# A change to a kernel

A Trainium2 kernel in raw Bass. Each change is traced through the code before it is run; then its result is given, and at the end why.

## The inputs

From the reference program:

~~~python
D_MODEL = 1024
BATCH = 1
SEQ = 512
DEPTH = 2
N_MIXERS = 2
N_SSM_LAYERS = (DEPTH + 1) // 2
N_ATT_LAYERS = DEPTH // 2
SSM_WIDTH = D_MODEL // 2
SSM_CH = 16
SSM_GROUPS = SSM_WIDTH // SSM_CH
SSM_STATE = 64
DT_MIN, DT_MAX = 1e-3, 1e-1
HEAD_DIM = 64
N_HEADS = D_MODEL // HEAD_DIM
N_KV_HEADS = N_HEADS // 4
KV_GROUP = N_HEADS // N_KV_HEADS
IDX_HEADS = max(4, D_MODEL // 128)
IDX_DIM = 64
TOPK_MAX = 256
Q_BLOCK = 128
ROPE_THETA = 10000.0
ATT_SPLITS = (N_HEADS * HEAD_DIM, N_KV_HEADS * HEAD_DIM, N_KV_HEADS * HEAD_DIM,
              IDX_HEADS * IDX_DIM, IDX_DIM, IDX_HEADS)
ATT_IN_COLS = sum(ATT_SPLITS)
D_FF = 4 * D_MODEL
NORM_EPS = 1e-6
DEPTH_2 = 1
GRID_W = 64
CTX_LEN = 256
A_HEADS = 8
A_KV_HEADS = 2
A_GROUP = A_HEADS // A_KV_HEADS
A_WIDTH = A_HEADS * HEAD_DIM
B_HEADS = 4
B_V_DIM = 2 * HEAD_DIM
B_WIDTH = B_HEADS * B_V_DIM
N_BRANCH = 2
A_Q_COLS = A_HEADS * HEAD_DIM
A_KV_COLS = A_KV_HEADS * HEAD_DIM
B_QK_COLS = B_HEADS * 2 * HEAD_DIM
def setup_inputs(seed=0):
    out = dict(first_inputs(seed))
    for name, value in second_inputs(seed + 1).items():
        if name != "x":
            out[name + "_2"] = value
    return out
def setup_inputs(seed=0):
    import zlib
    import numpy as np
    out = dict(_drawn_inputs(seed))
    spreads = {}
    factors = {'ssm_lam_re': 8.0,
     'ctx_2': 5.786,
     'b_ada_2': 4.837,
     'norm_attn_2': 8.0,
     'q_norm_a_2': 8.0,
     'k_norm_a_2': 8.0,
     'q_norm_b_2': 8.0,
     'k_norm_b_2': 8.0,
     'lambda_q1_2': 8.0,
     'lambda_k1_2': 8.0,
     'lambda_q2_2': 8.0,
     'lambda_k2_2': 8.0,
     'subln_b_2': 8.0,
     'norm_mlp_2': 4.029,
     'router_b_2': 8.0,
     'b_gate_2': 8.0,
     'b_up_2': 8.0,
     'b_down_2': 46.318}
    for name, (base, spread) in spreads.items():
        noise = np.random.default_rng([zlib.crc32(name.encode()), seed]).standard_normal(out[name].shape)
        drawn = base * np.exp(spread * noise) if base else spread * noise
        out[name] = __import__('jax').numpy.asarray(drawn.astype(out[name].dtype))
    for name, factor in factors.items():
        out[name] = (out[name] * factor).astype(out[name].dtype)
    return out
~~~

## The kernel

This version passes the check below. Parts that the changes do not touch are left out, as marked.

~~~python
from contextlib import ExitStack
import numpy as np
import concourse.bass as bass
from concourse import mybir
F32 = mybir.dt.float32
F32R = mybir.dt.float32r
I32 = mybir.dt.int32
U32 = mybir.dt.uint32
ALU = mybir.AluOpType
ACT = mybir.ActivationFunctionType
AX = mybir.AxisListType
P = 128
D = 1024
DT = D // P
S = 512
ST = S // P
CTX = 256
CT = CTX // P
NB = 512
NSLOT = 3
CHUNK = 8 * NB
# ... lines 22 to 26 left out
HD = 64
NH = 16
NKV = 4
IH = 8
TOPK = 128
EPS = 1e-6
AH = 8
BH = 4
KEYS = S + CTX
KT2 = KEYS // P
# ... lines 37 to 39 left out
NK = 4
# ... lines 41 to 82 left out
        self.sem, self.n = sem, 0
# ... lines 84 to 105 left out
class Kernel:
# ... lines 107 to 112 left out
        def sb_both(name, width, parts=1):
# ... lines 114 to 120 left out
        operand, (self.operand_r,) = sb_both("operand", DT * KEYS + 2 * D)
        self.operand = operand[:, :]
        self.turned = operand[:, 0:DT * KEYS].rearrange("p (k s) -> p k s", k=DT)
# ... lines 124 to 126 left out
        self.arena, self.arena_r = sb_both("arena", 9 * CHUNK, 9)
        self.ring = self.arena[:, 0:NSLOT * CHUNK].rearrange("p (n c) -> p n c", n=NSLOT)
        self.work = self.arena[:, (NSLOT + 1) * CHUNK:9 * CHUNK]
        self.small, (self.small_r,) = sb_both("small", 2304)
# ... lines 131 to 138 left out
        self.turned_flat = self.turned.rearrange("p k s -> p (k s)")
# ... lines 140 to 143 left out
        self.psum = ctx.enter_context(nc.psum_tensor("banks", [P, 8, NB], F32))
        self.loaded = [self.sem(f"weights_in_slot{i}") for i in range(NSLOT)]
    def sem(self, name):
        self.stage_sems.append(self.nc.alloc_semaphore(name=name))
        return self.stage_sems[-1]
    def col(self, name, i=0, n=None):
        at, width = COLS[name]
        return self.cols[:, at + i:at + (i + n if n else width)]
    def cst(self, name):
        at, width = CONST[name]
        return self.const[:, at:at + width]
# ... lines 155 to 166 left out
        at = slice((m % 2) * PIECE, (m % 2 + 1) * PIECE)
# ... lines 168 to 179 left out
    def parts(self, n, m, tiles):
# ... lines 181 to 202 left out
def norm_turned(k, tag, src, tiles, at, scale, shift=None, split=False, ahead=None):
    nc = k.nc
    rows = k.work[:, 16384:16384 + ST * D].rearrange("p (t d) -> p t d", t=ST)
# ... lines 206 to 209 left out
    with nc.Block() as block:
        @block.scalar
        def _(act):
# ... lines 213 to 218 left out
            for d in range(DT if split else 0):
                act.wait_ge(transposed, d + 1)
                nc.scalar.activation(k.x_high[:, d, :], k.psum[:, d, :], ACT.Identity,
                                     scale=scale[:, d:d + 1]).then_inc(placed_act, 1)
            for d in range(1, 1 if split else DT, 2):
                act.wait_ge(transposed, d + 1)
                nc.scalar.activation(k.turned[:, d, at:at + n], k.psum[:, d, 0:n], ACT.Identity,
                                     scale=scale[:, d:d + 1],
                                     bias=shift[:, d:d + 1] if shift is not None else 0.0)
# ... lines 228 to 257 left out
                    i = nc.tensor.transpose(k.psum[:, d, t * P:(t + 1) * P], rows[:, t, d * P:(d + 1) * P], k.cst("ident"))
# ... lines 259 to 261 left out
def project_residual(k, tag, chunk0, chunks, lhs, row, normed):
# ... lines 263 to 268 left out
    row_in, high, low, used, product, squares, mean_ready, root_ready, rstd_ready, scaled, added = (k.sem(f"{tag}_{n}") for n in names)
    pieces = 2 * chunks
    banks = lambda t: k.psum[:, 2 * t:2 * t + 2, :].rearrange("p b s -> p (b s)")
# ... lines 272 to 350 left out
    high, low, used, product, clipped, squared = (k.sem(f"{tag}_{n}") for n in names)
# ... lines 352 to 404 left out
def ssm_parameters(k):
# ... lines 406 to 417 left out
    with nc.Block() as block:
# ... lines 419 to 487 left out
        def _(pe):
# ... lines 489 to 494 left out
            for part in range(2):
                pe.wait_ge(bbar_ready, part + 1)
                flat = bbar[:, part].rearrange("p j c -> p (j c)")
                for i in range(WT):
                    t = nc.tensor.transpose(k.psum[:, 4 + part, i * P:(i + 1) * P], flat[:, i * P:(i + 1) * P], k.cst("ident"))
# ... lines 500 to 573 left out
def ssm_scan(k):
# ... lines 575 to 587 left out
    with nc.Block() as block:
# ... lines 589 to 619 left out
        def _(pool):
            for s in range(NJ + 2):
                if s < NJ:
                    re, im = input_bufs(s)
                    _, _, z_in, spare = bufs(s)
# ... lines 625 to 631 left out
                    nc.gpsimd.tensor_tensor(z_in, z_in, spare, ALU.subtract).then_inc(zin_im, 1)
# ... lines 633 to 639 left out
        def _(dve):
            V = nc.vector
            for s in range(NJ + 2):
                if s < NJ:
                    re, im = input_bufs(s)
                    z_in, spare, _, _ = bufs(s)
# ... lines 646 to 649 left out
                    V.tensor_tensor(spare, sin[:, s, :], im, ALU.mult).then_inc(in_dve, 1)
                    dve.wait_ge(in_dve, s + 1)
                    V.tensor_tensor(z_in, z_in, spare, ALU.add).then_inc(zin_re, 1)
# ... lines 653 to 671 left out
def ssm_gate(k):
    nc = k.nc
    y, z, gate, gated = (k.work[:, 2048 * i:2048 * (i + 1)].rearrange("p (n s) -> p n s", n=WT) for i in range(4))
    summed, gelu, product, opened = (k.sem(f"ssm_{n}") for n in ("summed", "gelu", "glu_product", "glu_opened"))
# ... lines 676 to 708 left out
HUGE = 3e38
# ... lines 710 to 724 left out
def attention_project(k, a):
# ... lines 726 to 728 left out
    units = [(c, t) for c in range(5) for t in range(ST)]
    tiles = {0: 4, 1: 4, 2: NKV, 3: 4, 4: 1}
    place = {0: ("q", 0), 1: ("q", 4), 2: ("k", 0), 3: ("qi", 0), 4: ("ki", 0)}
    names = ("high", "low", "used", "product", "staged", "turned", "placed", "rope")
    high, low, used, product, staged, turned, placed, chain = (k.sem(f"att_{n}") for n in names)
# ... lines 734 to 736 left out
        slot, at = (first + m // 2) % NSLOT, slice((m % 2) * PIECE, (m % 2 + 1) * PIECE) if m < 8 else slice(0, DT * 72)
        return k.ring[:, slot, at], k.arena_r[slot][:, at], k.arena_r[NSLOT][:, (m % 2) * PIECE:(m % 2) * PIECE + at.stop - at.start]
    with nc.Block() as block:
# ... lines 740 to 745 left out
        def _(pe):
            def turn(n):
                c, t = units[n]
                pe.wait_ge(staged, n + 1)
                if n >= 2:
                    pe.wait_ge(placed, n - 1)
                for f in range(tiles[c]):
                    i = nc.tensor.transpose(k.psum[:, 4 + n % 2, f * P:(f + 1) * P],
                                            a["staged"][:, n % 2, f * P:(f + 1) * P], k.cst("ident"))
                i.then_inc(turned, 1)
# ... lines 756 to 785 left out
        def _(act):
            def split_high(m):
                chunk = first + m // 2
                act.wait_ge(k.loaded[chunk % NSLOT], 16 * (chunk // NSLOT + 1))
# ... lines 790 to 792 left out
                nc.scalar.activation(w_high, raw, ACT.Copy).then_inc(high, 1)
            split_high(1)
            for n, (c, t) in enumerate(units):
# ... lines 796 to 799 left out
                act.wait_ge(turned, n + 1)
                m = tiles[c]
                nc.scalar.activation(a[name][:, f0:f0 + m, t * P:(t + 1) * P],
                                     k.psum[:, 4 + n % 2, 0:m * P].rearrange("p (f s) -> p f s", f=m), ACT.Copy,
                                     scale=HD ** -0.5 if name == "q" else 1.0).then_inc(placed, 1)
        @block.vector
        def _(dve):
# ... lines 807 to 827 left out
            for n, (c, t) in enumerate(units):
# ... lines 829 to 834 left out
                if n >= 2:
                    dve.wait_ge(turned, n - 1)
# ... lines 837 to 852 left out
def attention_select(k, a):
    nc = k.nc
    units = [(i, h) for i in range(1, ST) for h in range(IH)]
    relu = k.turned_flat[:, 0:2048].rearrange("p (b s) -> p b s", b=4)
    score = k.turned_flat[:, 2048:2048 + 3 * S].rearrange("p (t s) -> p t s", t=3)
    best = k.small[:, 0:24].rearrange("p (t c) -> p t c", t=3)
    product, clipped, summed, causal, chain = (k.sem(f"idx_{n}") for n in ("product", "clipped", "summed", "causal", "chain"))
    with nc.Block() as block:
        @block.tensor
        def _(pe):
            for n, (i, h) in enumerate(units):
                r, keys = HD * (h % 2), (i + 1) * P
                if n >= 4:
                    pe.wait_ge(clipped, n - 3)
                nc.tensor.matmul(k.psum[:, n % 4, 0:keys], a["qi"][r:r + HD, h // 2, i * P:(i + 1) * P],
                                 a["ki"][r:r + HD, 0, 0:keys], start=True, stop=True).then_inc(product, 1)
        @block.scalar
        def _(act):
            for n, (i, h) in enumerate(units):
# ... lines 872 to 877 left out
        def _(pool):
            nc.gpsimd.memset(a["bias"][:, 0, 0:P], 0.0).then_inc(causal, 1)
            pool.wait_ge(causal, 1)
            nc.gpsimd.affine_select(out=a["bias"][:, 0, 0:P], in_=a["bias"][:, 0, 0:P], pattern=[[-1, P]],
                                    compare_op=ALU.is_ge, fill=NEG, base=0, channel_multiplier=1).then_inc(causal, 1)
            for i in range(1, ST):
                pool.wait_ge(summed, IH * i)
                own = score[:, i - 1, i * P:(i + 1) * P]
# ... lines 886 to 888 left out
        def _(dve):
            own, V = Count(chain), nc.vector
            for i in range(1, ST):
                keys = (i + 1) * P
                for h in range(IH):
                    n = (i - 1) * IH + h
                    s = score[:, i - 1, 0:keys]
                    dve.wait_ge(clipped, n + 1)
                    w = a["wi"][:, i, h:h + 1]
                    if h == 0:
                        j = V.tensor_scalar(s, relu[:, n % 4, 0:keys], w, None, ALU.mult)
                    else:
                        dve.wait_ge(summed, n)
                        j = V.scalar_tensor_tensor(out=s, in0=relu[:, n % 4, 0:keys], scalar=w, in1=s,
                                                   op0=ALU.mult, op1=ALU.add)
                    j.then_inc(summed, 1)
            dve.wait_ge(causal, 1 + ST)
            later = range(1, ST)
            s = {i: score[:, i - 1, 0:(i + 1) * P] for i in later}
            found, taken = {}, {}
            for r in range(TOPK // 8):
                for i in later:
                    if r:
                        dve.wait_ge(own.sem, taken[i])
                    found[i] = own.by(V.max(best[:, i - 1, :], s[i]))
                for i in later:
                    dve.wait_ge(own.sem, found[i])
                    taken[i] = own.by(V.match_replace(s[i], best[:, i - 1, :], s[i], TAKEN))
            for i in later:
                dve.wait_ge(own.sem, taken[i])
                V.tensor_scalar(a["bias"][:, i, 0:(i + 1) * P], s[i], TAKEN, NEG, ALU.not_equal, ALU.mult)
# ... lines 920 to 1016 stand in the diff
    b = {}
    def take(name, at, tiles, width):
        b[name] = w[:, at:at + tiles * width].rearrange("p (f s) -> p f s", f=tiles)
        return at + tiles * width
    at = take("qa", 0, 4, S)
    at = take("ka", at, 2, KEYS)
    at = take("qb", at, BH, S)
    at = take("kb", at, BH, KEYS)
    at = take("va", at, KT2, P)
    at = take("vb", at, KT2, BH * P)
    b["free"] = w[:, at:16384]
    at = take("ya", 16384, 4, S)
    at = take("yb", at, BH, S)
    return b
@stage
def modulation(k):
    nc = k.nc
    m = k.mod[:, :].rearrange("p (m d w) -> p m d w", m=N_MOD, w=2)
    scale = k.affine[:, :].rearrange("p (n d) -> p n d", n=6)
    diag = k.work[:, 0:2 * D].rearrange("p (g d) -> p g d", g=2)
    chain, prods, sums, exps, diags, rows = (k.sem(f"mod_{n}") for n in ("chain", "prods", "sums", "exps", "diags", "rows"))
    lam_prod, lam_exp = k.stat[:, 0:2], k.stat[:, 2:4]
    context = k.work[:, 2 * D:2 * D + CT * D].rearrange("p (t d) -> p t d", t=CT)
    context_in = k.sem("context_in")
    with nc.Block() as block:
        @block.sync
        def _(sp):
            sp.dma_start(context, k.io["ctx"].rearrange("(t p) d -> p t d", p=P)).then_inc(context_in, 16)
            sp.dma_start(k.head_gains, k.io["rows"][8, 0:4 * HD].partition_broadcast(P)).then_inc(context_in, 16)
            sp.wait_ge(context_in, 32)
        @block.vector
        def _(dve):
# ... lines 1049 to 1052 left out
            for g, mod in enumerate((2, 5)):
                for d in range(DT):
                    V.tensor_scalar(diag[:, g, d * P:(d + 1) * P], k.cst("ident"), m[:, mod, d, 0:1], None,
                                    ALU.mult).then_inc(diags, 1)
            for n, (base, sh, sc, w) in enumerate((("norm_attn", 0, 1, 0), ("norm_attn", 0, 1, 1), ("norm_mlp", 3, 4, 0))):
                V.tensor_copy(scale[:, 2 * n + 1], m[:, sh, :, w])
                own.then_wait(dve, V.tensor_scalar(scale[:, 2 * n], m[:, sc, :, w], 1.0, None, ALU.add))
                own.then_wait(dve, V.tensor_tensor(scale[:, 2 * n], scale[:, 2 * n], k.col(base), ALU.mult))
# ... lines 1061 to 1063 left out
            for n in range(4):
                dve.wait_ge(rows, n + 1)
                V.tensor_copy(k.gate_rows[:, n * NB:(n + 1) * NB], k.psum[:, n, :])
        @block.tensor
        def _(pe):
            pe.wait_ge(prods, 1)
            nc.tensor.matmul(k.psum[:, 4, 0:2], k.cst("ones"), lam_prod, start=True, stop=True).then_inc(sums, 1)
            for g in range(2):
                for half in range(2):
                    pe.wait_ge(diags, DT * g + 4 * half + 4)
                    nc.tensor.matmul(k.psum[:, 2 * g + half, :], k.cst("ones"), diag[:, g, half * NB:(half + 1) * NB],
                                     start=True, stop=True).then_inc(rows, 1)
        @block.scalar
        def _(act):
            act.wait_ge(sums, 1)
            nc.scalar.activation(lam_exp, k.psum[:, 4, 0:2], ACT.Exp).then_inc(exps, 1)
    return context
@stage
def blend_project(k, b):
    nc = k.nc
    first = FIRST["qa"]
    units = ([("qa", t) for t in range(ST)] + [("kva", t) for t in range(ST + CT)] + [("qb", t) for t in range(ST)]
# ... lines 1086 to 1090 left out
    free = b["free"][:, 0:3584].rearrange("p (n c) -> p n c", n=7)
# ... lines 1092 to 1097 left out
    small = late[:, 2, 0:96].rearrange("p (n c) -> p n c", c=8)
# ... lines 1099 to 1102 left out
    product, copied, squared, meaned, rooted, staged_s, turned, placed, chain, v_copied = (k.sem(f"blend_{n}") for n in names)
# ... lines 1104 to 1106 left out
    with nc.Block() as block:
# ... lines 1108 to 1113 left out
        def _(pe):
            for n in range(len(units) + 2):
# ... lines 1116 to 1126 left out
                if 0 <= m < M:
                    c, t = units[m]
                    pe.wait_ge(staged_s, m + 1)
                    if m >= 2:
                        pe.wait_ge(placed, m - 1)
# ... lines 1132 to 1134 left out
                    i.then_inc(turned, 1)
        @block.scalar
        def _(act):
            for n in range(len(units) + 3):
                if n < len(units):
# ... lines 1140 to 1142 left out
                    if c == "vb":
                        nc.scalar.activation(b["vb"][:, t, :], ps, ACT.Copy).then_inc(copied, 1)
                    else:
# ... lines 1146 to 1148 left out
                        nc.scalar.activation(raw[n % 2][:, 0:wd], ps[:, 0:wd], ACT.Copy).then_inc(copied, 1)
# ... lines 1150 to 1155 left out
                if 0 <= m < M:
                    c, t = units[m]
                    tiles = 2 if c == "kva" else 4
                    act.wait_ge(turned, m + 1)
                    dst = b["ka" if c == "kva" else c]
                    nc.scalar.activation(dst[:, :, token0(t):token0(t) + P],
                                         k.psum[:, 4 + m % 2, 0:tiles * P].rearrange("p (f s) -> p f s", f=tiles),
                                         ACT.Copy, scale=HD ** -0.5 if c[0] == "q" else 1.0).then_inc(placed, 1)
        @block.vector
        def _(dve):
# ... lines 1166 to 1168 left out
            for m in range(M + 1):
                if m < M:
                    c, t = units[m]
                    heads = 2 if c == "kva" else 8
                    dve.wait_ge(squared, m + 1)
                    own.then_wait(dve, V.tensor_reduce(ssq[m % 2][:, 0:heads], heads_of(squares[m % 2], heads), AX.X, ALU.add))
# ... lines 1175 to 1179 left out
                c, t = units[n]
# ... lines 1181 to 1184 left out
                own.then_wait(dve, V.reciprocal(r, root[n % 2][:, 0:heads]))
# ... lines 1186 to 1189 left out
                if c == "kva":
                    V.tensor_copy(b["va"][:, t, :], raw[n % 2][:, P:2 * P])
                if n >= 2:
                    dve.wait_ge(turned, n - 1)
# ... lines 1194 to 1200 left out
                else:
                    own.then_wait(dve, V.tensor_tensor(y, y, gain, ALU.mult))
                    yp = y.rearrange("p h (c two) -> p h c two", two=2)
                    a1 = heads_of(m1, heads).rearrange("p h (c two) -> p h c two", two=2)
                    a2 = heads_of(m2, heads).rearrange("p h (c two) -> p h c two", two=2)
                    op = o.rearrange("p h (c two) -> p h c two", two=2)
                    half = [P, heads, HD // 2]
                    cos = rope[:, 0, t, :].unsqueeze(1).broadcast_to(half)
                    sin = rope[:, 1, t, :].unsqueeze(1).broadcast_to(half)
                    V.tensor_tensor(a1[:, :, :, 0], yp[:, :, :, 0], cos, ALU.mult)
                    V.tensor_tensor(a1[:, :, :, 1], yp[:, :, :, 1], cos, ALU.mult)
                    V.tensor_tensor(a2[:, :, :, 0], yp[:, :, :, 1], sin, ALU.mult)
                    own.then_wait(dve, V.tensor_tensor(a2[:, :, :, 1], yp[:, :, :, 0], sin, ALU.mult))
                    V.tensor_tensor(op[:, :, :, 0], a1[:, :, :, 0], a2[:, :, :, 0], ALU.subtract)
                    j = V.tensor_tensor(op[:, :, :, 1], a1[:, :, :, 1], a2[:, :, :, 1], ALU.add)
                    if c == "kva":
                        own.then_wait(dve, j)
                    else:
                        j.then_inc(staged_s, 1)
                if c == "kva":
                    V.tensor_copy(out[:, 0:4 * HD].rearrange("p (h b c) -> p h b c", b=2, c=HD),
                                  y.unsqueeze(2).broadcast_to([P, 2, 2, HD])).then_inc(staged_s, 1)
# ... lines 1223 to 1309 stand in the diff
    units = [(i, h) for i in range(ST) for h in range(BH)]
    N = len(units)
    prob = [x.rearrange("p (m s) -> p m s", m=2) for x in (b["free"][:, 0:2 * KEYS], b["free"][:, 2 * KEYS:4 * KEYS],
                                                           k.small[:, 0:2 * KEYS])]
    prob_t = b["free"][:, 4 * KEYS:5 * KEYS]
    flat = k.psum.rearrange("p b s -> p (b s)")
    scores = lambda m: flat[:, 2 * NB * m:2 * NB * m + KEYS]
    turned_bank = flat[:, 4 * NB:4 * NB + KEYS]
    top, total, inv = (k.stat[:, 8 * j:8 * j + 8] for j in range(3))
    names = ("score", "topped", "exp", "inverse", "weight", "scaled", "mixed", "turned", "placed", "product", "kept")
    (score, topped, exped, inverse, weight, scaled, mixed, turned, placed, product,
     kept) = (k.sem(f"branch_b_{n}") for n in names)
    def at(x, n, m):
        j = (2 * n + m) % 8
        return x[:, j:j + 1]
    with nc.Block() as block:
        @block.tensor
        def _(pe):
            for n in range(N + 3):
                if n < N:
                    i, h = units[n]
                    for m in range(2):
                        if n >= 1:
                            pe.wait_ge(exped, 2 * n - 1 + m)
                        for lo, hi in ((0, S), (S, KEYS)):
                            j = nc.tensor.matmul(scores(m)[:, lo:hi], b["qb"][HD * m:HD * (m + 1), h, i * P:(i + 1) * P],
                                                 b["kb"][HD * m:HD * (m + 1), h, lo:hi], start=True, stop=True)
                        j.then_inc(score, 1)
                m = n - 2
                if 0 <= m < N:
                    pe.wait_ge(mixed, m + 1)
                    if m >= 1:
                        pe.wait_ge(placed, m)
                    for t in range(KT2):
                        j = nc.tensor.transpose(turned_bank[:, t * P:(t + 1) * P], prob[m % 3][:, 0, t * P:(t + 1) * P],
                                                k.cst("ident"))
                    j.then_inc(turned, 1)
                m = n - 3
                if 0 <= m < N:
                    i, h = units[m]
                    pe.wait_ge(placed, m + 1)
                    if m >= 2:
                        pe.wait_ge(kept, m - 1)
                    for t in range(KT2):
                        j = nc.tensor.matmul(k.psum[:, 6 + m % 2, 0:P], b["vb"][:, t, h * P:(h + 1) * P],
                                             prob_t[:, t * P:(t + 1) * P], start=(t == 0), stop=(t == KT2 - 1))
                    j.then_inc(product, 1)
        @block.vector
        def _(dve):
            V = nc.vector
            for n in range(N + 3):
                if n < N:
                    for m in range(2):
                        dve.wait_ge(score, 2 * n + m + 1)
                        V.tensor_reduce(at(top, n, m), scores(m), AX.X, ALU.max, negate=True).then_inc(topped, 1)
                u = n - 1
                if 0 <= u < N:
                    for m in range(2):
                        dve.wait_ge(exped, 2 * u + m + 1)
                        V.reciprocal(at(inv, u, m), at(total, u, m)).then_inc(inverse, 1)
                    dve.wait_ge(inverse, 2 * u + 2)
                    V.tensor_tensor(at(inv, u, 1), at(inv, u, 1), k.neg_lam, ALU.mult).then_inc(weight, 1)
                    dve.wait_ge(weight, u + 1)
                    dve.wait_ge(scaled, u + 1)
                    V.scalar_tensor_tensor(out=prob[u % 3][:, 0, :], in0=prob[u % 3][:, 1, :], scalar=at(inv, u, 1),
                                           in1=prob[u % 3][:, 0, :], op0=ALU.mult, op1=ALU.add).then_inc(mixed, 1)
                u = n - 3
                if u >= 0:
                    i, h = units[u]
                    dve.wait_ge(product, u + 1)
                    V.tensor_copy(b["yb"][:, h, i * P:(i + 1) * P], k.psum[:, 6 + u % 2, 0:P]).then_inc(kept, 1)
        @block.scalar
        def _(act):
            for n in range(N + 2):
                if n < N:
                    for m in range(2):
                        act.wait_ge(topped, 2 * n + m + 1)
                        if n >= 3:
                            act.wait_ge(turned, n - 2)
                        nc.scalar.activation(prob[n % 3][:, m, :], scores(m), ACT.Exp, bias=at(top, n, m),
                                             accum_out=at(total, n, m)).then_inc(exped, 1)
                m = n - 2
                if m >= 0:
                    act.wait_ge(turned, m + 1)
                    if m >= 1:
                        act.wait_ge(product, m)
                    nc.scalar.activation(prob_t, turned_bank, ACT.Copy).then_inc(placed, 1)
        @block.gpsimd
        def _(pool):
            for n in range(N):
                pool.wait_ge(inverse, 2 * n + 1)
                nc.gpsimd.tensor_scalar(prob[n % 3][:, 0, :], prob[n % 3][:, 0, :], at(inv, n, 0), 1.0,
                                        ALU.mult, ALU.mult).then_inc(scaled, 1)
@stage
def blend_subnorm(k, b):
# ... lines 1405 to 1407 left out
    squared, summed, meaned, rooted, chain = (k.sem(f"subln_{n}") for n in ("squared", "summed", "meaned", "rooted", "chain"))
    with nc.Block() as block:
# ... lines 1410 to 1417 left out
        def _(pe):
            for h in range(BH):
                pe.wait_ge(squared, h + 1)
                nc.tensor.matmul(k.psum[:, h, :], k.cst("ones"), sq[:, h], start=True, stop=True).then_inc(summed, 1)
        @block.vector
        def _(dve):
# ... lines 1424 to 1428 left out
            for h in range(BH):
                dve.wait_ge(rooted, h + 1)
                own.then_wait(dve, V.reciprocal(sq[:, h], sq[:, h]))
# ... lines 1432 to 1434 left out
def blend_merge(k, b):
    nc = k.nc
    first = FIRST["ga"]
    tiles = lambda x, n: x.rearrange("p (f s) -> p f s", f=n)
# ... lines 1439 to 1443 left out
    (high, low, x_high_ready, x_low_ready, y_high_ready, y_low_ready, used, gate_product, product, opened, gated,
     added) = (k.sem(f"merge_{n}") for n in names)
# ... lines 1446 to 1450 left out
        slot, at = chunk_of(m) % NSLOT, slice(PIECE, 2 * PIECE) if m % 3 == 1 else slice(0, PIECE)
        return k.ring[:, slot, at], k.arena_r[slot][:, at], k.arena_r[NSLOT][:, (m % 2) * PIECE:(m % 2 + 1) * PIECE]
    with nc.Block() as block:
# ... lines 1454 to 1490 left out
        def _(act):
            def split_high(m):
                act.wait_ge(k.loaded[chunk_of(m) % NSLOT], 16 * (chunk_of(m) // NSLOT + 1))
# ... lines 1494 to 1496 left out
                nc.scalar.activation(w_high, raw, ACT.Copy).then_inc(high, 1)
            split_high(0)
            for d in range(DT):
                nc.scalar.activation(x_high[:, d, :], k.turned[:, d, 0:S], ACT.Copy).then_inc(x_high_ready, 1)
            split_high(1)
            act.wait_ge(x_low_ready, DT)
            for d in range(DT):
                nc.scalar.activation(y_high[:, d, :], y[:, d, :], ACT.Copy).then_inc(y_high_ready, 1)
# ... lines 1505 to 1514 left out
        def _(dve):
# ... lines 1516 to 1521 left out
            for d in range(DT):
                dve.wait_ge(x_high_ready, d + 1)
                V.tensor_tensor(x_low[:, d, :], k.turned[:, d, 0:S], x_high[:, d, :].bitcast(F32), ALU.subtract).then_inc(x_low_ready, 1)
# ... lines 1525 to 1557 left out
    at = 2 * CHUNK
# ... lines 1559 to 1582 left out
    for name, rows in (("tokens_dram", S), ("routed", PAD_ROWS + P)):
# ... lines 1584 to 1593 left out
def route(k, e):
    nc = k.nc
    rows = [k.work[:, 11264 + D * t:11264 + D * (t + 1)] for t in range(3)] + [k.gate_rows[:, 0:D]]
    free = k.work[:, 8192:11264]
    NA = ST * NK
# ... lines 1599 to 1611 left out
    spare = take(NA * NE).rearrange("p (a e) -> p a e", a=NA)
# ... lines 1613 to 1615 left out
    total, top = take(ST), take(ST)
# ... lines 1617 to 1681 left out
            nc.tensor.transpose(k.psum[:, 4, 0:P], listed, k.cst("ident")).then_inc(list_turned, 1)
# ... lines 1683 to 1844 left out
            nc.tensor.transpose(k.psum[:, 0, 0:P], k.cst("ident"), k.cst("ident")).then_inc(used, 1)
# ... lines 1846 to 1975 left out
def combine(k, e, stored):
    nc = k.nc
    rows = k.arena[:, 0:ST * NK * D].rearrange("p (t n d) -> p t n d", t=ST, n=NK)
# ... lines 1979 to 1983 left out
    diagonals, product, partial, summed, gated, added = (k.sem(f"combine_{n}") for n in names)
# ... lines 1985 to 2019 left out
                    V.tensor_scalar(diag[:, 2 * t + n, :], k.cst("ident"), w(t, n), None, ALU.mult).then_inc(diagonals, 1)
# ... lines 2021 to 2038 left out
def shape_constants():
    out = np.zeros((P, NCONST), np.float32)
    def put(name, a):
        at, width = CONST[name]
# ... lines 2043 to 2049 left out
    inv = np.power(np.float32(10000.0), -np.arange(half, dtype=np.float32) * np.float32(2.0) / np.float32(HD)).astype(np.float32)
    ang = (pos[:, None] * inv[None, :]).astype(np.float32)
    tiles = lambda a: a.reshape(ST, P, -1).transpose(1, 0, 2)
    put("rope1", np.stack([tiles(np.cos(ang.astype(np.float64))), tiles(np.sin(ang.astype(np.float64)))], 1))
    pairs, grid_w = HD // 4, 64
    row, col = np.repeat(np.arange(S // grid_w), grid_w), np.tile(np.arange(grid_w), S // grid_w)
    inv = (np.float32(1.0) / np.power(np.float32(10000.0), np.arange(pairs, dtype=np.float32) / np.float32(pairs))).astype(np.float32)
# ... lines 2057 to 2067 left out
def lay_out(inp):
# ... lines 2069 to 2071 left out
        at, width = COLS[name]
# ... lines 2073 to 2099 left out
        at = FIRST[name]
# ... lines 2101 to 2126 left out
    rows = np.zeros((12, D), np.float32)
# ... lines 2128 to 2151 left out
        gains, row = k.col("gains"), k.io["rows"]
# ... lines 2153 to 2200 left out
~~~

## The check

Each version is built for the chip and then run in the instruction-level simulator with its race detector on. The run must end, and the outputs must be finite and agree with the reference within bounds. A version can fail by a data race, a semaphore race, a deadlock, NaN or inf, wrong values, a read of memory that it has not written, or a refusal by the build. The simulator fills memory that was never written with NaN and refuses most reads of bytes that still belong to an earlier tile.

## Change 1, to the kernel above

~~~diff
--- before.py
+++ after.py
@@ -920,97 +920,117 @@
 @stage
 def attention_heads(k, a):
     nc = k.nc
-    units = [(i, h) for i in range(ST) for h in range(NH)]
+    units = [(i, g) for i in range(ST) for g in range(NH // 2)]
     N = len(units)
-    flat = k.turned_flat
-    minus = flat[:, 0:1024].rearrange("p (b s) -> p b s", b=2)
-    prob = flat[:, 1024:2560].rearrange("p (b s) -> p b s", b=3)
-    prob_t = flat[:, 2560:3584].rearrange("p (b s) -> p b s", b=2)
+    minus = k.operand[:, 0:2048].rearrange("p (b s) -> p b s", b=4)
+    prob = k.operand[:, 2048:5120].rearrange("p (b s) -> p b s", b=6)
+    prob_t = k.operand[:, 5120:7168].rearrange("p (b s) -> p b s", b=4)
     top, total, inv = (k.stat[:, 8 * j:8 * j + 8] for j in range(3))
-    names = ("score", "masked", "exp", "inverse", "scaled", "turned", "placed", "product", "kept")
-    score, masked, exped, inverse, scaled, turned, placed, product, kept = (k.sem(f"heads_{n}") for n in names)
+    names = ("score", "masked", "exp", "inverse", "scaled", "turned", "placed_even", "placed_odd", "product", "kept")
+    score, masked, exped, inverse, scaled, turned, placed_even, placed_odd, product, kept = (k.sem(f"heads_{n}") for n in names)
+    def at(x, n, e):
+        j = (2 * n + e) % 8
+        return x[:, j:j + 1]
     with nc.Block() as block:
         @block.tensor
         def _(pe):
             for n in range(N + 3):
                 if n < N:
-                    i, h = units[n]
-                    r, keys = HD * (h % 2), (i + 1) * P
+                    i, g = units[n]
+                    keys = (i + 1) * P
                     if n >= 2:
-                        pe.wait_ge(masked, n - 1)
-                    nc.tensor.matmul(k.psum[:, n % 2, 0:keys], a["q"][r:r + HD, h // 2, i * P:(i + 1) * P],
-                                     a["k"][r:r + HD, h // 4, 0:keys], start=True, stop=True).then_inc(score, 1)
+                        pe.wait_ge(masked, 2 * (n - 1))
+                    for e in range(2):
+                        rows = slice(HD * e, HD * (e + 1))
+                        nc.tensor.matmul(k.psum[:, 2 * (n % 2) + e, 0:keys], a["q"][rows, g, i * P:(i + 1) * P],
+                                         a["k"][rows, g // 2, 0:keys], start=True, stop=True).then_inc(score, 1)
                 m = n - 2
                 if 0 <= m < N:
-                    i, h = units[m]
-                    pe.wait_ge(scaled, m + 1)
-                    if m >= 2:
-                        pe.wait_ge(placed, m - 1)
-                    for b in range(i + 1):
-                        j = nc.tensor.transpose(k.psum[:, 2 + m % 2, b * P:(b + 1) * P],
-                                                prob[:, m % 3, b * P:(b + 1) * P], k.cst("ident"))
-                    j.then_inc(turned, 1)
+                    i, g = units[m]
+                    for e in range(2):
+                        pe.wait_ge(scaled, 2 * m + e + 1)
+                        if m >= 1:
+                            pe.wait_ge(placed_odd if e else placed_even, m)
+                        for b in range(i + 1):
+                            j = nc.tensor.transpose(k.psum[:, 4 + e, b * P:(b + 1) * P],
+                                                    prob[:, 2 * (m % 3) + e, b * P:(b + 1) * P], k.cst("ident"))
+                        j.then_inc(turned, 1)
                 m = n - 3
                 if 0 <= m < N:
-                    i, h = units[m]
-                    r, pair = HD * (h % 2), m // 2
-                    pe.wait_ge(placed, m + 1)
-                    if h % 2 == 0 and pair >= 2:
-                        pe.wait_ge(kept, pair - 1)
+                    i, g = units[m]
+                    pe.wait_ge(placed_even, m + 1)
+                    pe.wait_ge(placed_odd, m + 1)
+                    if m >= 2:
+                        pe.wait_ge(kept, m - 1)
                     for b in range(i + 1):
-                        j = nc.tensor.matmul(k.psum[r:r + HD, 4 + pair % 2, 0:P],
-                                             a["v"][:, b, (h // 4) * HD:(h // 4 + 1) * HD],
-                                             prob_t[:, m % 2, b * P:(b + 1) * P], start=(b == 0), stop=(b == i),
-                                             tile_position=(0, r))
+                        for e in range(2):
+                            j = nc.tensor.matmul(k.psum[HD * e:HD * (e + 1), 6 + m % 2, 0:P],
+                                                 a["v"][:, b, (g // 2) * HD:(g // 2 + 1) * HD],
+                                                 prob_t[:, 2 * (m % 2) + e, b * P:(b + 1) * P], start=(b == 0), stop=(b == i),
+                                                 tile_position=(0, HD * e))
                     j.then_inc(product, 1)
         @block.vector
         def _(dve):
             V = nc.vector
-            for n in range(N + 5):
+            for n in range(N + 4):
+                m = n - 1
+                if 0 <= m < N:
+                    for e in range(2):
+                        dve.wait_ge(exped, 2 * m + e + 1)
+                        V.reciprocal(at(inv, m, e), at(total, m, e)).then_inc(inverse, 1)
                 if n < N:
-                    i, h = units[n]
+                    i, g = units[n]
                     keys = (i + 1) * P
-                    dve.wait_ge(score, n + 1)
-                    if n >= 2:
-                        dve.wait_ge(exped, n - 1)
-                    V.tensor_tensor_reduce(minus[:, n % 2, 0:keys], k.psum[:, n % 2, 0:keys], a["bias"][:, i, 0:keys],
-                                           -1.0, HUGE, ALU.add, ALU.min, top[:, n % 8:n % 8 + 1]).then_inc(masked, 1)
-                if 1 <= n <= N:
-                    m = n - 1
-                    dve.wait_ge(exped, m + 1)
-                    V.reciprocal(inv[:, m % 8:m % 8 + 1], total[:, m % 8:m % 8 + 1]).then_inc(inverse, 1)
+                    for e in range(2):
+                        dve.wait_ge(score, 2 * n + e + 1)
+                        if n >= 2:
+                            dve.wait_ge(exped, 2 * (n - 2) + e + 1)
+                        V.tensor_tensor_reduce(minus[:, 2 * (n % 2) + e, 0:keys], k.psum[:, 2 * (n % 2) + e, 0:keys],
+                                               a["bias"][:, i, 0:keys], -1.0, HUGE, ALU.add, ALU.min,
+                                               at(top, n, e)).then_inc(masked, 1)
+                m = n - 2
+                if 0 <= m < N:
+                    i, g = units[m]
+                    keys = (i + 1) * P
+                    dve.wait_ge(turned, 2 * m + 2)
+                    if m >= 2:
+                        dve.wait_ge(product, m - 1)
+                    V.tensor_copy(prob_t[:, 2 * (m % 2) + 1, 0:keys], k.psum[:, 5, 0:keys]).then_inc(placed_odd, 1)
                 m = n - 4
-                if 0 <= m < N and m % 2 == 1:
-                    i, h = units[m]
+                if 0 <= m < N:
+                    i, g = units[m]
                     dve.wait_ge(product, m + 1)
-                    V.tensor_copy(a["out"][:, h // 2, i * P:(i + 1) * P], k.psum[:, 4 + (m // 2) % 2, 0:P]).then_inc(kept, 1)
+                    V.tensor_copy(a["out"][:, g, i * P:(i + 1) * P], k.psum[:, 6 + m % 2, 0:P]).then_inc(kept, 1)
         @block.scalar
         def _(act):
             for n in range(N + 2):
                 if n < N:
-                    i, h = units[n]
+                    i, g = units[n]
                     keys = (i + 1) * P
-                    act.wait_ge(masked, n + 1)
-                    if n >= 3:
-                        act.wait_ge(turned, n - 2)
-                    nc.scalar.activation(prob[:, n % 3, 0:keys], minus[:, n % 2, 0:keys], ACT.Exp,
-                                         bias=top[:, n % 8:n % 8 + 1], scale=-1.0,
-                                         accum_out=total[:, n % 8:n % 8 + 1]).then_inc(exped, 1)
+                    for e in range(2):
+                        act.wait_ge(masked, 2 * n + e + 1)
+                        if n >= 3:
+                            act.wait_ge(turned, 2 * (n - 3) + e + 1)
+                        if n >= 4:
+                            act.wait_ge(inverse, 2 * (n - 4) + e + 1)
+                        nc.scalar.activation(prob[:, 2 * (n % 3) + e, 0:keys], minus[:, 2 * (n % 2) + e, 0:keys], ACT.Exp,
+                                             bias=at(top, n, e), scale=-1.0, accum_out=at(total, n, e)).then_inc(exped, 1)
                 m = n - 2
                 if m >= 0:
-                    i, h = units[m]
+                    i, g = units[m]
                     keys = (i + 1) * P
-                    act.wait_ge(turned, m + 1)
+                    act.wait_ge(turned, 2 * m + 1)
                     if m >= 2:
                         act.wait_ge(product, m - 1)
-                    nc.scalar.activation(prob_t[:, m % 2, 0:keys], k.psum[:, 2 + m % 2, 0:keys],
-                                         ACT.Copy).then_inc(placed, 1)
+                    nc.scalar.activation(prob_t[:, 2 * (m % 2), 0:keys], k.psum[:, 4, 0:keys],
+                                         ACT.Copy).then_inc(placed_even, 1)
         @block.gpsimd
         def _(pool):
-            for n, (i, h) in enumerate(units):
-                pool.wait_ge(inverse, n + 1)
-                p = prob[:, n % 3, 0:(i + 1) * P]
-                nc.gpsimd.tensor_scalar(p, p, inv[:, n % 8:n % 8 + 1], 1.0, ALU.mult, ALU.mult).then_inc(scaled, 1)
+            for n, (i, g) in enumerate(units):
+                for e in range(2):
+                    pool.wait_ge(inverse, 2 * n + e + 1)
+                    p = prob[:, 2 * (n % 3) + e, 0:(i + 1) * P]
+                    nc.gpsimd.tensor_scalar(p, p, at(inv, n, e), 1.0, ALU.mult, ALU.mult).then_inc(scaled, 1)
     return lambda ki: a["out"][:, ki, :]
 def blend_layout(k):
     w = k.work
@@ -1223,87 +1243,112 @@
 @stage
 def blend_heads_a(k, b):
     nc = k.nc
-    units = [(i, h) for i in range(ST) for h in range(AH)]
+    units = [(i, g) for i in range(ST) for g in range(AH // 2)]
     N = len(units)
-    prob = b["free"][:, 0:3 * KEYS].rearrange("p (n s) -> p n s", n=3)
-    prob_t = b["free"][:, 3 * KEYS:5 * KEYS].rearrange("p (n s) -> p n s", n=2)
+    spare = k.arena[:, NSLOT * CHUNK:(NSLOT + 1) * CHUNK]
+    two = lambda x: x.rearrange("p (e s) -> p e s", e=2)
+    prob = [two(x) for x in (spare[:, 0:2 * KEYS], spare[:, 2048:2048 + 2 * KEYS], b["free"][:, 0:2 * KEYS])]
+    prob_t = [two(x) for x in (b["free"][:, 2 * KEYS:4 * KEYS], k.small[:, 0:2 * KEYS])]
     flat = k.psum.rearrange("p b s -> p (b s)")
-    scores = lambda n: flat[:, 2 * NB * (n % 2):2 * NB * (n % 2) + KEYS]
-    turned_bank = flat[:, 4 * NB:4 * NB + KEYS]
+    scores = [flat[:, 2 * NB * e:2 * NB * e + KEYS] for e in range(2)]
+    turned_banks = flat[:, 4 * NB:4 * NB + KEYS]
     top, total, inv = (k.stat[:, 8 * j:8 * j + 8] for j in range(3))
-    names = ("score", "topped", "exp", "inverse", "scaled", "turned", "placed", "product", "kept")
-    score, topped, exped, inverse, scaled, turned, placed, product, kept = (k.sem(f"branch_a_{n}") for n in names)
+    names = ("score", "topped", "exp", "inverse", "scaled", "turned", "placed_even", "placed_odd", "product", "kept")
+    (score, topped, exped, inverse, scaled, turned, placed_even, placed_odd, product,
+     kept) = (k.sem(f"branch_a_{n}") for n in names)
+    def at(x, n, e):
+        j = (2 * n + e) % 8
+        return x[:, j:j + 1]
     with nc.Block() as block:
         @block.tensor
         def _(pe):
+            def turn(m, e):
+                pe.wait_ge(scaled, 2 * m + e + 1)
+                if e:
+                    pe.wait_ge(placed_even, m + 1)
+                elif m >= 1:
+                    pe.wait_ge(placed_odd, m)
+                for t in range(KT2):
+                    j = nc.tensor.transpose(turned_banks[:, t * P:(t + 1) * P], prob[m % 3][:, e, t * P:(t + 1) * P],
+                                            k.cst("ident"))
+                j.then_inc(turned, 1)
             for n in range(N + 3):
                 if n < N:
-                    i, h = units[n]
-                    r = HD * (h % 2)
-                    if n >= 2:
-                        pe.wait_ge(exped, n - 1)
+                    i, g = units[n]
                     for lo, hi in ((0, S), (S, KEYS)):
-                        j = nc.tensor.matmul(scores(n)[:, lo:hi], b["qa"][r:r + HD, h // 2, i * P:(i + 1) * P],
-                                             b["ka"][r:r + HD, h // 4, lo:hi], start=True, stop=True)
-                    j.then_inc(score, 1)
-                m = n - 2
-                if 0 <= m < N:
-                    pe.wait_ge(scaled, m + 1)
-                    if m >= 1:
-                        pe.wait_ge(placed, m)
-                    for t in range(KT2):
-                        j = nc.tensor.transpose(turned_bank[:, t * P:(t + 1) * P], prob[:, m % 3, t * P:(t + 1) * P],
-                                                k.cst("ident"))
-                    j.then_inc(turned, 1)
+                        for e in range(2):
+                            if n >= 1 and lo == 0:
+                                pe.wait_ge(exped, 2 * (n - 1) + e + 1)
+                            rows = slice(HD * e, HD * (e + 1))
+                            j = nc.tensor.matmul(scores[e][:, lo:hi], b["qa"][rows, g, i * P:(i + 1) * P],
+                                                 b["ka"][rows, g // 2, lo:hi], start=True, stop=True)
+                            if hi == KEYS:
+                                j.then_inc(score, 1)
+                if 0 <= n - 2 < N:
+                    turn(n - 2, 0)
                 m = n - 3
                 if 0 <= m < N:
-                    i, h = units[m]
-                    r, pair = HD * (h % 2), m // 2
-                    pe.wait_ge(placed, m + 1)
-                    if h % 2 == 0 and pair >= 2:
-                        pe.wait_ge(kept, pair - 1)
+                    i, g = units[m]
+                    pe.wait_ge(placed_odd, m + 1)
+                    if m >= 2:
+                        pe.wait_ge(kept, m - 1)
                     for t in range(KT2):
-                        j = nc.tensor.matmul(k.psum[r:r + HD, 6 + pair % 2, 0:P], b["va"][:, t, (h // 4) * HD:(h // 4 + 1) * HD],
-                                             prob_t[:, m % 2, t * P:(t + 1) * P], start=(t == 0), stop=(t == KT2 - 1),
-                                             tile_position=(0, r))
+                        for e in range(2):
+                            j = nc.tensor.matmul(k.psum[HD * e:HD * (e + 1), 6 + m % 2, 0:P],
+                                                 b["va"][:, t, (g // 2) * HD:(g // 2 + 1) * HD],
+                                                 prob_t[m % 2][:, e, t * P:(t + 1) * P], start=(t == 0), stop=(t == KT2 - 1),
+                                                 tile_position=(0, HD * e))
                     j.then_inc(product, 1)
+                if 0 <= n - 2 < N:
+                    turn(n - 2, 1)
         @block.vector
         def _(dve):
             V = nc.vector
             for n in range(N + 4):
                 if n < N:
-                    dve.wait_ge(score, n + 1)
-                    V.tensor_reduce(top[:, n % 8:n % 8 + 1], scores(n), AX.X, ALU.max, negate=True).then_inc(topped, 1)
-                if 1 <= n <= N:
-                    m = n - 1
-                    dve.wait_ge(exped, m + 1)
-                    V.reciprocal(inv[:, m % 8:m % 8 + 1], total[:, m % 8:m % 8 + 1]).then_inc(inverse, 1)
-                m = n - 4
-                if 0 <= m < N and m % 2 == 1:
-                    i, h = units[m]
+                    for e in range(2):
+                        dve.wait_ge(score, 2 * n + e + 1)
+                        V.tensor_reduce(at(top, n, e), scores[e], AX.X, ALU.max, negate=True).then_inc(topped, 1)
+                m = n - 3
+                if 0 <= m < N:
+                    i, g = units[m]
                     dve.wait_ge(product, m + 1)
-                    V.tensor_copy(b["ya"][:, h // 2, i * P:(i + 1) * P], k.psum[:, 6 + (m // 2) % 2, 0:P]).then_inc(kept, 1)
+                    V.tensor_copy(b["ya"][:, g, i * P:(i + 1) * P], k.psum[:, 6 + m % 2, 0:P]).then_inc(kept, 1)
+                m = n - 2
+                if 0 <= m < N:
+                    dve.wait_ge(turned, 2 * m + 2)
+                    if m >= 2:
+                        dve.wait_ge(product, m - 1)
+                    V.tensor_copy(prob_t[m % 2][:, 1, :], turned_banks).then_inc(placed_odd, 1)
+                if n < N:
+                    for e in range(2):
+                        dve.wait_ge(exped, 2 * n + e + 1)
+                        V.reciprocal(at(inv, n, e), at(total, n, e)).then_inc(inverse, 1)
         @block.scalar
         def _(act):
             for n in range(N + 2):
-                if n < N:
-                    act.wait_ge(topped, n + 1)
-                    if n >= 3:
-                        act.wait_ge(turned, n - 2)
-                    nc.scalar.activation(prob[:, n % 3, :], scores(n), ACT.Exp, bias=top[:, n % 8:n % 8 + 1],
-                                         accum_out=total[:, n % 8:n % 8 + 1]).then_inc(exped, 1)
                 m = n - 2
                 if m >= 0:
-                    act.wait_ge(turned, m + 1)
+                    act.wait_ge(turned, 2 * m + 1)
                     if m >= 2:
                         act.wait_ge(product, m - 1)
-                    nc.scalar.activation(prob_t[:, m % 2, :], turned_bank, ACT.Copy).then_inc(placed, 1)
+                    nc.scalar.activation(prob_t[m % 2][:, 0, :], turned_banks, ACT.Copy).then_inc(placed_even, 1)
+                if n < N:
+                    for e in range(2):
+                        act.wait_ge(topped, 2 * n + e + 1)
+                        if n >= 3:
+                            act.wait_ge(turned, 2 * (n - 3) + e + 1)
+                        if n >= 4:
+                            act.wait_ge(inverse, 2 * (n - 4) + e + 1)
+                        nc.scalar.activation(prob[n % 3][:, e, :], scores[e], ACT.Exp, bias=at(top, n, e),
+                                             accum_out=at(total, n, e)).then_inc(exped, 1)
         @block.gpsimd
         def _(pool):
             for n in range(N):
-                pool.wait_ge(inverse, n + 1)
-                nc.gpsimd.tensor_scalar(prob[:, n % 3, :], prob[:, n % 3, :], inv[:, n % 8:n % 8 + 1], 1.0,
-                                        ALU.mult, ALU.mult).then_inc(scaled, 1)
+                for e in range(2):
+                    pool.wait_ge(inverse, 2 * n + e + 1)
+                    nc.gpsimd.tensor_scalar(prob[n % 3][:, e, :], prob[n % 3][:, e, :], at(inv, n, e), 1.0,
+                                            ALU.mult, ALU.mult).then_inc(scaled, 1)
 @stage
 def blend_heads_b(k, b):
     nc = k.nc
~~~

### Trace

1. Hunk by hunk.
- `attention_heads`, setup: units become head pairs (i, g), with N = 4*8 = 32. `minus`, `prob` and `prob_t` move to `k.operand` columns 0:2048, 2048:5120 and 5120:7168. `placed` splits in two, and `at` indexes eight `k.stat` columns.
- `attention_heads`, tensor: scores go to banks 0 to 3, transposes to banks 4 and 5, products to 6 and 7.
- `attention_heads`, vector: it takes over the odd copy. Scalar gains an `inverse` wait. Pool does two scalings per unit.
- `blend_heads_a`, setup: N = 4*4 = 16. `prob` lives in arena chunk 3 (`spare`) and in `b["free"]`; `prob_t` lives in `free` and `k.small`. Scores use banks 0-1 and 2-3, transposes 4-5, products 6-7.
- `blend_heads_a`, engines: `turn(m, e)` is called twice per unit around the product, and the vector and scalar loops are reordered.

2. Extents. `operand` has DT*KEYS + 2*D = 6144 + 2048 = 8192 columns, so 7168 fits. `minus` is 4 × 512, `prob` 6 × 512, `prob_t` 4 × 512. Does the new range 3584:7168 hold live data? `attention_select` has already overwritten 0:3584. Where the entries of `a` lie, and who else uses columns 6144 and up, stands in left-out lines. The printed lines show no conflict.

3. Head mapping. Old head h = 2g + e gives h//2 = g, h%2 = e and h//4 = g//2. The q rows, k tile g//2, v columns g//2 and output tile g all match. Branch A maps the same way: AH//2 = 4 tiles in `ya` and two in `ka`.

4. Attention scores. At n=0 and 1 PE fills banks 0,1 then 2,3 with no wait. At n=2 it waits `masked` >= 2, which is both reads of unit 0. At n=31 it waits 60, units 0 to 29. Could the two row tiles (partitions 0:64 and 64:128) collide in PSUM? The Trainium skill's PSUM page makes different row tiles in one bank an error; bank 2*(n%2)+e keeps e=0 and e=1 in separate banks.

5. Attention `minus` and the statistics. DVE overwrites `minus` slot 2*(n%2)+e after `exped` >= 2*(n-2)+e+1, exactly the earlier reader. `at` repeats every four units.
- `top` of unit n is rewritten after DVE has waited on exped for unit n-1.
- `total` of unit n is guarded by `act.wait_ge(inverse, 2 * (n - 4) + e + 1)`.
- `inv` of unit m is written in DVE trip m+1. Its old reader is Pool on unit m-4. In trip m DVE waited `turned` for unit m-2, and PE issued that only after `scaled`, so Pool has finished.

6. Attention `prob`. Unit 3 reuses slots 0,1 and ACT waits `turned` >= 1, then 2. PE increments in order e=0, e=1, so 2*(n-3)+e+1 is the right transpose. Pool scales after `inverse`, which follows `exped`. PE waits `scaled` >= 2m+e+1. One engine increments each semaphore, so no count can be met by another source.

7. Attention transposes and products. Bank 4+e for unit m needs the copy of unit m-1: `placed_odd if e else placed_even` >= m. ACT reads bank 4 while PE writes bank 5, which are separate banks. `prob_t` slot 2*(m%2)+e is rewritten after `product` >= m-1, meaning units up to m-2 are done. PE requires both placed counts >= m+1. Bank 6+m%2 is rewritten after `kept` >= m-1.
Do the two interleaved accumulations clear each other's bits? `start=(b == 0)` clears only the quadrants written, and e=0 covers partitions 0-63, e=1 64-127. They use different column tiles and the same rows. The one increment sits on the last matmul; the TensorE page says matmuls finish in program order.

8. Attention deadlock. PE trip n needs from DVE `masked` n-2, `inverse` n-2 through Pool, odd copy n-3 and kept n-5. All of these belong to DVE trips up to n-1. It needs even copy n-3 from ACT trip n-1. DVE trip n needs exped n-1 (ACT n-1), score n and turned n-2 (PE n), and product n-4. ACT trip n needs masked n, turned n-3, then turned n-2 and product n-4. The dependency runs PE(n), DVE(n), ACT(n), PE(n+1), with no cycle. The tail: PE trip 34 does product 31, and DVE trip 35 keeps unit 31. ACT trip 33 copies unit 31.

9. Branch A space. `free` is 16384 - (2048+1536+2048+3072+768+3072) = 3840 columns; the uses end at 4*768 = 3072. `spare` uses 0:1536 and 2048:3584 of 4096. `small` uses 0:1536 of 2304. Can a prefetch strike `spare`? The ring covers only NSLOT chunks, 0 to 2, and chunk 3 is the split's scratch, which `blend_merge` rewrites itself. `blend_heads_b` overwrites the same part of `small` before reading it, so no later value can depend on it there.

10. Branch A scores. e=0 occupies columns 0:768 (banks 0 and 1), e=1 1024:1792 (banks 2 and 3). Each matmul stays in one bank: (0,512) or (512,768). The next unit waits `exped` >= 2*(n-1)+e+1 at `lo == 0`, before either half of that e. The second half comes later in the same queue. `score` rises only at `hi == KEYS`, e=0 then e=1, hence 2n+e+1. DVE's maximum precedes the exponential through `topped`, so ACT and DVE never read one bank pair together.

11. Branch A, the shared transpose bank. Unit 0: `turn(0,0)`, ACT copies at turned 1, `turn(0,1)` waits placed_even 1, DVE copies at turned 2. `turn(1,0)` waits placed_odd 1. Thus each of the four accesses is strictly alternated. The product of m waits placed_odd m+1, and PE itself waited placed_even m+1 in the previous trip. `prob_t[m % 2]` rewrites wait product m-1 on both engines.

12. Branch A deadlock, as the suspicious place is `turn(n-2, 1)` waiting on ACT inside the same trip. PE trip 5: score 5 (exped of unit 4, ACT trip 4), `turn(3,0)` (scaled 3; placed_odd of unit 2, DVE trip 4), product 2 (kept >= 1), `turn(3,1)`. The last needs ACT trip 5's copy, placed before the exponential: turned 7 from `turn(3,0)` and product >= 2, units 0 and 1, PE trip 4. So ACT advances.
DVE trip 5: maxima 5, keep 2 (product 3, before `turn(3,1)`), odd copy 3 (turned 8), reciprocals 5 (exped 12, ACT trip 5). ACT's exp 5 needs topped 12, already posted, turned 5 and 6, and inverse 3 and 4. It closes. Last trips: PE 18 does product 15, DVE 18 keeps it, ACT 17 copies 15.

13. Branch A statistics. `inv` of unit n comes at the end of DVE trip n, after turned for unit n-2, which implies Pool finished n-4. `total` has the explicit inverse wait; `top` follows exped n-1. `prob[n % 3]` waits turned 2*(n-3)+e+1.

14. Operand legality. GpSimd touches only SBUF. `tensor_tensor_reduce` takes one PSUM input, the other is SBUF bias. The copies from banks 4-5 go through ACT and DVE.

15. Weighing. No fault was found. The riskiest access is the alternating use of `turned_banks`, closed by `pe.wait_ge(placed_even, m + 1)` and `pe.wait_ge(placed_odd, m)`. The residual doubt is the unseen owner of `operand` columns from 6144 and of arena chunk 3. The forecast is a pass.

Verdict before the run: it passes the check (chance of passing: 86 in 100).

### Result

The version passed the check. It also gave the right result on a Trainium2 chip.

## Why change 1 passed

A near version failed with a data race:

~~~text
PsumBankConflict: PSUM bank conflict (core 0): PE WRITE(banks) and the earlier PE WRITE(banks) both use PSUM bank 1, partitions 0-31, and nothing orders them: the earlier instruction is PE instruction #5071 and engine PE is only synchronized with PE instructions through #5069. PSUM collision: two Tensor Engine matmuls from different row tiles (stationary operands at SBUF partitions 64 and 0, tiling mode 64x128) write the same PSUM bank quadrant (partitions 0-127 and 0-127) without ordering. The PE array runs different row tiles of one tiling mode concurrently; on trn2 this is NRT error 1004 (PSUM_COLLISION) at 4 or more fp32 columns per matmul and silently wrong sums at 1-2 columns.
[cut]
~~~

From that version to this one (the hunks that bear on the fault; 3 others are left out):

~~~diff
--- before.py
+++ after.py
@@ -1251,8 +1251,6 @@
     prob_t = [two(x) for x in (b["free"][:, 2 * KEYS:4 * KEYS], k.small[:, 0:2 * KEYS])]
     flat = k.psum.rearrange("p b s -> p (b s)")
-    scores = lambda n, e: flat[:, KEYS * (2 * (n % 2) + e):KEYS * (2 * (n % 2) + e + 1)]
-    turned_bank = flat[:, 6 * NB:6 * NB + KEYS]
-    out = lambda m: flat[:, 6 * NB + KEYS + P * (m % 2):6 * NB + KEYS + P * (m % 2 + 1)]
-    parts = ((0, 0, S), (1, 0, CTX), (1, CTX, KEYS), (0, S, KEYS))
+    scores = [flat[:, 2 * NB * e:2 * NB * e + KEYS] for e in range(2)]
+    turned_banks = flat[:, 4 * NB:4 * NB + KEYS]
     top, total, inv = (k.stat[:, 8 * j:8 * j + 8] for j in range(3))
     names = ("score", "topped", "exp", "inverse", "scaled", "turned", "placed_even", "placed_odd", "product", "kept")
@@ -1272,20 +1270,21 @@
                     pe.wait_ge(placed_odd, m)
                 for t in range(KT2):
-                    j = nc.tensor.transpose(turned_bank[:, t * P:(t + 1) * P], prob[m % 3][:, e, t * P:(t + 1) * P], k.cst("ident"))
+                    j = nc.tensor.transpose(turned_banks[:, t * P:(t + 1) * P], prob[m % 3][:, e, t * P:(t + 1) * P],
+                                            k.cst("ident"))
                 j.then_inc(turned, 1)
             for n in range(N + 3):
+                if n < N:
+                    i, g = units[n]
+                    for lo, hi in ((0, S), (S, KEYS)):
+                        for e in range(2):
+                            if n >= 1 and lo == 0:
+                                pe.wait_ge(exped, 2 * (n - 1) + e + 1)
+                            rows = slice(HD * e, HD * (e + 1))
+                            j = nc.tensor.matmul(scores[e][:, lo:hi], b["qa"][rows, g, i * P:(i + 1) * P],
+                                                 b["ka"][rows, g // 2, lo:hi], start=True, stop=True)
+                            if hi == KEYS:
+                                j.then_inc(score, 1)
                 if 0 <= n - 2 < N:
                     turn(n - 2, 0)
-                if n < N:
-                    i, g = units[n]
-                    if n >= 2:
-                        pe.wait_ge(exped, 2 * (n - 1))
-                    for e, lo, hi in parts:
-                        rows = slice(HD * e, HD * (e + 1))
-                        j = nc.tensor.matmul(scores(n, e)[:, lo:hi], b["qa"][rows, g, i * P:(i + 1) * P],
-                                             b["ka"][rows, g // 2, lo:hi], start=True, stop=True)
-                    j.then_inc(score, 1)
-                if 0 <= n - 2 < N:
-                    turn(n - 2, 1)
                 m = n - 3
                 if 0 <= m < N:
~~~

The weakest place is the score matmuls of `blend_heads_a`. The two heads of a pair contract over `rows = slice(HD * e, HD * (e + 1))`, so they sit in row tiles 0 and 64, and no wait orders one head's matmul behind the other's (the `exped` waits look to the unit before). The rule, from the message and the Trainium skill's PSUM page, is that different row tiles of one tiling mode must not write one bank quadrant unordered.

`scores = [flat[:, 2 * NB * e:2 * NB * e + KEYS] for e in range(2)]` keeps it: e=0 takes columns 0:768, banks 0 and 1, and e=1 takes 1024:1792, banks 2 and 3. Reuse by the next unit waits on `exped`.

The near version packed the areas at multiples of `KEYS`. For even n, e=0 held 0:768 and e=1 held 768:1536, so both had half of bank 1 (512:1024). Its `parts` puts `(1, 0, CTX)` at 768:1024 and, two matmuls later, `(0, S, KEYS)` at 512:768. These are the only two writes of bank 1 in a unit, and they fit the message, which says bank 1 and stationary operands at partitions 64 and 0. Disjoint columns did not help, and queue order did not count as ordering. By the same sums odd n shares bank 4 (not reported).

`attention_heads` gives each head its own bank, `2 * (n % 2) + e`.

The trace in hindsight. The forecast was right. Step 10 decided it: "e=0 occupies columns 0:768 (banks 0 and 1), e=1 1024:1792 (banks 2 and 3)". The row-tile rule was put only in step 4, for `attention_heads`; step 10 gave the bank numbers without naming that hazard, and step 15 ranked `turned_banks` as the riskiest access instead of the score banks.



Steps 2 and 15 rested on left-out lines for `operand` from column 6144 up and for arena chunk 3. The pass settles both doubts for the tested inputs, and the chip result agrees.

To carry over. When a change issues two matmuls whose stationary operands start at different partition halves with no wait between them, compute the PSUM bank of every output piece. Areas 768 fp32 columns wide packed end to end can share a bank, and for different row tiles of one tiling mode that write the same bank quadrant, disjoint columns or queue order do not make that safe.
